# A change to a kernel

A Trainium2 kernel in raw Bass. Each change is traced through the code before it is run; then its result is given, and at the end why.

## The inputs

From the reference program:

~~~python
D_MODEL = 1024
BATCH = 1
SEQ = 1024
DEPTH = 1
GRID_W = 64
CTX_LEN = 256
RWKV_WIDTH = 512
RWKV_HEAD = 64
RWKV_HEADS = RWKV_WIDTH // RWKV_HEAD
DECAY_LORA = 32
AAA_LORA = 32
GATE_LORA = 96
DIFF_WIDTH = D_MODEL - RWKV_WIDTH
DIFF_HEAD = 64
DIFF_HEADS = DIFF_WIDTH // (2 * DIFF_HEAD)
D_FF = 2816
CONV_W = 3
Q_BLOCK = 128
ROPE_THETA = 10000.0
NORM_EPS = 1e-6
LN_X_EPS = 64e-5
SUBLN_EPS = 1e-5
ATTN_SCALE = DIFF_HEAD ** -0.5
RWKV_SPLITS = (RWKV_WIDTH, 2 * RWKV_WIDTH, 3 * RWKV_WIDTH,
               3 * RWKV_WIDTH + DECAY_LORA, 3 * RWKV_WIDTH + DECAY_LORA + AAA_LORA)
RWKV_COLS = 3 * RWKV_WIDTH + DECAY_LORA + AAA_LORA + GATE_LORA
DIFF_QK = DIFF_HEADS * 2 * DIFF_HEAD
DIFF_V = DIFF_HEADS * 2 * DIFF_HEAD
IN_COLS = RWKV_COLS + 2 * DIFF_QK + DIFF_V
DEPTH_2 = 2
N_META = 16
N_MIXERS = 2
N_CONV_LAYERS = (DEPTH_2 + 1) // 2
N_GLA_LAYERS = DEPTH_2 // 2
DN_ALPHA = (2 * DEPTH_2) ** 0.25
DN_BETA = (8 * DEPTH_2) ** -0.25
LN_EPS = 1e-5
RMS_EPS = 1e-6
def setup_inputs(seed=0):
    out = dict(first_inputs(seed))
    for name, value in second_inputs(seed + 1).items():
        if name != "x":
            out[name + "_2"] = value
    return out
def setup_inputs(seed=0):
    import zlib
    import numpy as np
    out = dict(_drawn_inputs(seed))
    spreads = {}
    factors = {'g_pre_mix': 2.872,
     'g_post_mix': 3.077,
     'g_pre_ffn': 2.941,
     'g_post_ffn': 3.453,
     'w2_fwd': 7.788,
     'a0_fwd': 8.0,
     'w2_bwd': 8.0,
     'a0_bwd': 8.0,
     'ln_x_w': 5.985,
     'ln_x_b': 8.0,
     'lam_k1': 3.397,
     'lam_q2': 8.0,
     'subln_w': 4.074,
     'ffn_conv_b': 4.678,
     'conv_b_in_2': 8.0,
     'conv_b_dw_2': 8.0,
     'conv_norm_g_2': 8.0,
     'conv_norm_b_2': 8.0,
     'conv_b_out_2': 3.739,
     'gla_b_a_2': 8.0,
     'gla_norm_g_2': 8.0}
    for name, (base, spread) in spreads.items():
        noise = np.random.default_rng([zlib.crc32(name.encode()), seed]).standard_normal(out[name].shape)
        drawn = base * np.exp(spread * noise) if base else spread * noise
        out[name] = jnp.asarray(drawn.astype(out[name].dtype))
    for name, factor in factors.items():
        out[name] = (out[name] * factor).astype(out[name].dtype)
    return out
~~~

## The kernel

This version passes the check below. Parts that the changes do not touch are left out, as marked.

~~~python
from contextlib import ExitStack
from concourse import mybir
F32 = mybir.dt.float32
I32 = mybir.dt.int32
ALU = mybir.AluOpType
ACT = mybir.ActivationFunctionType
AX = mybir.AxisListType
P = 128
BANK = 512
D = 1024
KD = D // P
SEQ, CTX, META = 1024, 256, 16
# ... lines 13 to 19 left out
ALL = CTX + SEQ
# ... lines 21 to 32 left out
RSPANS = ((0, CTX), (CTX, CTX + 512), (CTX + 512, ALL))
# ... lines 34 to 36 left out
    def then_inc(self, sem, by):
        return self
class Engine:
    def __init__(self, engine=None):
        self.e, self.covered = engine, {}
    def wait_ge(self, sem, value):
        if self.e is not None and self.covered.get(sem.name, 0) < value:
            self.covered[sem.name] = value
            self.e.wait_ge(sem, value)
# ... lines 46 to 72 left out
    def reduce(self, out, a, op, negate=False):
        if self.e is None:
            return Unissued()
        return self.e.tensor_reduce(out, a, AX.X, op, negate=negate)
# ... lines 77 to 95 left out
        self.sem, self.step, self.n, self.total, self.at = sem, by, 0, 0, {}
        self.numbered = False
    def tick(self, *key):
        self.n += self.step
        if key:
            self.note(*key)
        return self.sem, self.step
# ... lines 103 to 105 left out
    def by(self, *key):
        return self.sem, self.at[key] if self.numbered else self.at.get(key, 0)
# ... lines 108 to 121 left out
        before, self.held[self.turn] = self.held[self.turn], key
# ... lines 123 to 132 left out
        self.t, self.at, self.cols = tensor, 0, cols
    def take(self, n, **shape):
        n0, self.at = self.at, self.at + n
# ... lines 136 to 149 left out
class Kernel:
    def __init__(self, nc, io, ctx):
# ... lines 152 to 154 left out
        self.ps = ctx.enter_context(nc.psum_tensor("psum_all", [P, 8 * BANK], F32))
# ... lines 156 to 158 left out
        self.bank = self.slots([self.ps[:, i * BANK:(i + 1) * BANK] for i in range(8)])
    def new_signal(self, name, by=1):
# ... lines 161 to 175 left out
def load_block(K, sy, key, w, c0, n, k0=0, k=KD):
# ... lines 177 to 182 left out
def open_block(K, eng, key, n, k=KD):
# ... lines 184 to 186 left out
    bank, ended = (ring or K.bank).take(*key)
# ... lines 188 to 214 left out
def opening_memory(K):
    sb, io = K.sb, K.io
    K.w_at = sb.at
    sb.take(3 * SLOT)
    K.weights = K.slots([sb.view(K.w_at + i * SLOT, SLOT) for i in range(3)])
    K.ident, K.ones = sb.take(P), sb.take(P)
    K.zero, K.spare = sb.view(42000, P), sb.view(42200, P * 7, m=7)
    K.staging = [sb.view(40000 + i * P, P) for i in range(7)]
    K.before_at = sb.at
    K.before, K.upto = sb.take(P), sb.take(P)
    K.later_at = sb.at
    K.later, K.from_ = sb.take(P), sb.take(P)
    K.level = {"upper": sb.take(P * 7, m=7), "lower": sb.take(P * 7, m=7)}
    K.heads = sb.take(P)
    K.groups = parameter_groups(io)
    total = sum(n for g in K.groups for _, _, n, _ in g)
    K.par = sb.take(total)
    K.col, K.par_at, K.group_at, at = {}, {}, [], 0
# ... lines 233 to 238 left out
    K.silu_c = sb.take(16).rearrange("p (k two) -> p k two", two=2)
    K.mod, K.modc = sb.take(48), sb.take(16)
    K.gs1, K.gs1c = sb.take(KD), sb.take(KD)
    K.hT_at = sb.at
    K.hT = sb.take(KD * ALL, k=KD)
    raw_at = 26200
    assert sb.at <= raw_at
    K.raw = sb.view(raw_at, 3 * 4 * D).rearrange("p (g i d) -> p g i d", g=3, i=4)
    K.raw_stat, K.raw_junk = sb.view(38500, 10), sb.view(38520, D)
    K.mod_row = [sb.view(43200 + i * 512, 512) for i in range(2)]
    K.silu_wide = sb.view(44300, KD * 32, k=KD)
    K.pick = sb.view(44560, 2)
    x = io["x"][0].rearrange("(i p) d -> p i d", p=P)
    cx = io["ctx"][0].rearrange("(i p) d -> p i d", p=P)
    K.row_groups = [(cx, 0, 2, 0), (x, 0, 4, CTX), (x, 4, 4, CTX + 512)]
# ... lines 254 to 292 left out
def opening_scalar(K, se):
# ... lines 294 to 314 left out
    for g, (_, _, n, col) in enumerate(K.row_groups):
# ... lines 316 to 321 left out
    for j in range(1, KD, 2):
        se.wait_ge(*O.s.by("turned", j))
        for a, b, scale, shift in ((CTX, ALL, K.gs1, K.mod), (0, CTX, K.gs1c, K.modc)):
            x = K.hT[:, j, a:b]
            se.activation(x, x, ACT.Identity, scale=scale[:, j:j + 1], bias=shift[:, j:j + 1]).then_inc(*O.s.tick("first_norm", j, a))
def opening_vector(K, ve):
    O = K.opening
    V = O.v
# ... lines 330 to 338 left out
    ve.reduce(K.pick, K.ident.rearrange("p (g n) -> p n g", n=32)[:, 0:2, :], ALU.add).then_inc(*V.tick("pick"))
    params(0)
    def scaled(g):
# ... lines 342 to 345 left out
        ve.ts(stat, stat, 1.0 / D, ALU.mult, 1e-6, ALU.add).then_inc(*V.tick("mean", g))
# ... lines 347 to 367 left out
        _, _, n, col = K.row_groups[g]
# ... lines 369 to 393 left out
    for j in range(0, KD, 2):
        for a, b, scale, shift in ((CTX, ALL, K.gs1, K.mod), (0, CTX, K.gs1c, K.modc)):
# ... lines 396 to 403 left out
        bank = open_bank(K, te, "params", g)
# ... lines 405 to 407 left out
        bank = open_bank(K, te, "mod", block)
# ... lines 409 to 415 left out
        bank = open_bank(K, te, "mod_turned", block)
# ... lines 417 to 449 left out
def attention_memory(K):
    sb = K.sb
    K.yd_at = sb.at
    K.ydT = sb.take(4 * SEQ, h=4)
    K.q, K.k = sb.take(4 * SEQ, h=4), sb.take(4 * ALL, h=4)
    K.v = sb.take(10 * DIFF, i=10)
    at = sb.at
    K.cos, K.sin = sb.take(SEQ), sb.take(SEQ)
    K.rot = [sb.take(BANK), sb.take(BANK)]
    sb.at = at
    K.lam = sb.take(8)
    K.p0, K.p1 = [sb.take(ALL) for _ in range(3)], [sb.take(ALL) for _ in range(2)]
    K.pT = sb.take(ALL)
    K.stats = sb.take(4 * 16)
    K.ssq = sb.take(32)
    K.sq_junk = sb.take(P)
    K.o_rows = K.ydT.rearrange("p h (i e) -> p h i e", e=P)
    K.scores = [K.ps[:, 0:ALL], K.ps[:, ALL:2 * ALL]]
    K.turn_bank = {0: K.ps[:, 6 * BANK:7 * BANK], 4: K.ps[:, 7 * BANK:8 * BANK], 8: K.ps[:, 5 * BANK:5 * BANK + 256]}
    K.weigh_bank = K.ps[:, 5 * BANK + 256:5 * BANK + 384]
    K.score_done = K.new_signal("softmax_score_done")
    K.yd_dram = K.nc.dram_tensor("yd_spill", (P, 4, SEQ), F32).ap()
    sb.at = K.yd_at
# ... lines 473 to 481 left out
        return hT[:, k, CTX + a:CTX + b]
    w = open_block(K, te, ("q",), 512)
    for j in range(4):
        for s, (a, b) in enumerate(SPANS[:2]):
            bank = open_bank(K, te, "q", j, s)
            product(te, bank, lambda k: w[:, k, j * P:(j + 1) * P], lambda k: rows(k, a, b),
                    KD).then_inc(*H.t.tick("q", j, s))
    K.weights.end(("q",), H.t.now())
    for e in (K.opening.v, K.opening.s):
        te.wait_ge(*e.final())
    w = open_block(K, te, ("k",), 512)
    for j in range(4):
        for s, (a, b) in enumerate(SPANS):
            bank = open_bank(K, te, "k", j, s)
            product(te, bank[:, 0:b - a], lambda k: w[:, k, j * P:(j + 1) * P], lambda k: hT[:, k, a:b],
                    KD).then_inc(*H.t.tick("k", j, s))
    K.weights.end(("k",), H.t.now())
    w = open_block(K, te, ("v",), 512)
    for i in range(10):
        bank = open_bank(K, te, "v", i)
        product(te, bank, lambda k: hT[:, k, i * P:(i + 1) * P], lambda k: w[:, k, :], KD).then_inc(*H.t.tick("v", i))
    K.weights.end(("v",), H.t.now())
def heads_scalar(K, se):
    H = K.heads_
    for s in K.opening.ends():
        se.wait_ge(*s)
    for name, to in (("rope_cos", K.cos), ("rope_sin", K.sin)):
        se.dma_start(to, K.io[name]).then_inc(*K.dma("rope").tick())
    def turned(n):
        for half in range(2):
            x, rot, _ = rope_views(K, n, half)
            if n >= 4:
                se.wait_ge(*H.v.by("k", n - 4))
            se.wait_ge(*H.s.by("qk", n))
            if n:
                se.wait_ge(*H.v.by("rope", n - 1, half))
            for at in range(0, P, 64):
                se.activation(rot[at:at + 32, :], x[at + 32:at + 64, :], ACT.Copy, scale=-1.0).then_inc(*H.s.tick())
                se.activation(rot[at + 32:at + 64, :], x[at:at + 32, :], ACT.Copy).then_inc(*H.s.tick("rope", n, half))
    for j in range(4):
        for s in range(2):
            se.wait_ge(*H.t.by("q", j, s))
            se.activation(K.q[:, j, s * 512:(s + 1) * 512], K.bank.view("q", j, s), ACT.Copy,
                          scale=HEAD ** -0.5).then_inc(*H.s.tick("qk", j))
            K.bank.end(("q", j, s), H.s.now())
    for j in range(4):
        a, b = SPANS[1]
        se.wait_ge(*H.t.by("k", j, 1))
        se.activation(K.k[:, j, a:b], K.bank.view("k", j, 1), ACT.Copy).then_inc(*H.s.tick("qk", 4 + j))
        K.bank.end(("k", j, 1), H.s.now())
        turned(j)
    for i in range(10):
        se.wait_ge(*H.t.by("v", i))
        se.activation(K.v[:, i, :], K.bank.view("v", i), ACT.Copy).then_inc(*H.s.tick())
        K.bank.end(("v", i), H.s.now())
        if i < 4:
            turned(4 + i)
def heads_vector(K, ve):
    H = K.heads_
    for s in K.opening.ends():
        ve.wait_ge(*s)
    def rope(n):
        ve.wait_ge(*K.dma("rope").final())
        for half in range(2):
            x, rot, cols = rope_views(K, n, half)
            ve.wait_ge(*H.s.by("rope", n, half))
            ve.tt(rot, rot, K.sin[:, cols], ALU.mult).then_inc(*H.v.tick())
            ve.tt(x, x, K.cos[:, cols], ALU.mult).then_inc(*H.v.tick())
            ve.wait_ge(*H.v.now())
            ve.tt(x, x, rot, ALU.add).then_inc(*H.v.tick("rope", n, half))
    for j in range(4):
        for s in (0, 2):
            a, b = SPANS[s]
            ve.wait_ge(*H.t.by("k", j, s))
            ve.copy(K.k[:, j, a:b], K.bank.view("k", j, s)[:, 0:b - a]).then_inc(*H.v.tick("k", j))
            K.bank.end(("k", j, s), H.v.now())
        rope(j)
    for j in range(4):
        rope(4 + j)
def heads_sync(K, sy):
# ... lines 562 to 568 stand in the diff
    A, pT, v = K.softmax, K.pT, K.v
    for s in K.heads_.ends():
        te.wait_ge(*s)
    def scores(n):
        h, i = WORK[n]
        if n:
            te.wait_ge(*A.s.by("exp", n - 1, 0))
            te.wait_ge(*A.s.by("exp", n - 1, 1))
        for part, (m, a, b) in SCORES.items():
            rows = slice(m * HEAD, (m + 1) * HEAD)
            if part == "C":
                te.wait_ge(*K.score_done.by(n, "D"))
            te.matmul(K.scores[m][:, a:b], K.q[rows, h, i * P:(i + 1) * P],
                      K.k[rows, h, a:b]).then_inc(*K.score_done.tick(n, part))
    def turns(n):
        te.wait_ge(*A.v.by("combined", n))
        for g, bank in K.turn_bank.items():
            w = min(4, 10 - g)
            if n:
                te.wait_ge(*A.s.by("turned", n - 1, g))
            for kk in range(w):
                done = te.transpose(bank[:, kk * P:(kk + 1) * P], K.p0[n % 3][:, (g + kk) * P:(g + kk + 1) * P], K.ident)
            done.then_inc(*A.t.tick("turns", n, g))
    def weigh(n):
        h, i = WORK[n]
        te.wait_ge(*(A.s.by("weighed", n - 1) if n else A.s.by("lam_exp")))
        te.wait_ge(*A.s.by("turned", n, 8))
        product(te, K.weigh_bank, lambda kk: pT[:, kk * P:(kk + 1) * P], lambda kk: v[:, kk, h * P:(h + 1) * P],
                10).then_inc(*A.t.tick("weigh", n))
    last = len(WORK) - 1
    for n in range(last + 3):
        if n <= last:
            scores(n)
        if n == 0:
            te.wait_ge(*A.v.by("lam_products"))
            te.matmul(K.weigh_bank[:, 0:2], K.ones, K.lam[:, 0:2]).then_inc(*A.t.tick("lam"))
        if n > 2:
            weigh(n - 3)
        if n > 1:
            turns(n - 2)
        if n == last + 1:
            te.wait_ge(*A.s.by("exp", last, 0))
            te.wait_ge(*A.s.by("exp", last, 1))
            K.bank.turn = -1
            for x in range(5):
                turn_head(K, te, *divmod(x, 2))
def turn_head(K, te, h, g):
    A = K.softmax
    te.wait_ge(*A.v.by("normed", h, g))
    bank = open_bank(K, te, "yd", h, g)
    for i in range(4):
        done = te.transpose(bank[:, i * P:(i + 1) * P], K.o_rows[:, h, 4 * g + i, :], K.ident)
    done.then_inc(*A.t.tick("yd", h, g))
def last_weigh(K, te):
    A, n = K.softmax, len(WORK) - 1
    te.wait_ge(*A.s.by("weighed", n - 1))
    te.wait_ge(*A.s.by("turned", n, 8))
    product(te, K.weigh_bank, lambda kk: K.pT[:, kk * P:(kk + 1) * P], lambda kk: K.v[:, kk, 3 * P:4 * P],
            10).then_inc(*A.t.tick("weigh", n))
def softmax_vector(K, ve):
    A = K.softmax
    V = A.v
    for s in K.heads_.ends():
        ve.wait_ge(*s)
    lam, prod, neg_lam = K.lam, K.lam[:, 0:2], K.lam[:, 4:5]
    pair = lambda n: K.par[:, K.par_at[n]:K.par_at[n] + 2]
    ve.tt(prod, pair("lam_q1"), pair("lam_k1"), ALU.mult).then_inc(*V.tick("lam_products"))
    def negative_lam():
        ve.wait_ge(*A.s.by("lam_exp"))
        ve.tt(neg_lam, lam[:, 3:4], lam[:, 2:3], ALU.subtract).then_inc(*V.tick())
        ve.wait_ge(*V.now())
# ... lines 640 to 653 stand in the diff
        ve.wait_ge(*A.s.by("exp", n, 1))
        if n >= 4:
            ve.wait_ge(*A.s.by("weighed", n - 4))
        ve.recip(s_[:, 10:12], s_[:, 8:10]).then_inc(*V.tick())
        ve.wait_ge(*V.now())
        ve.stt(s_[:, 12:13], s_[:, 11:12], neg_lam, s_[:, 8:9], ALU.mult, ALU.mult).then_inc(*V.tick())
        ve.wait_ge(*V.now())
        ve.stt(K.p0[n % 3], K.p1[n % 2], s_[:, 12:13], K.p0[n % 3], ALU.mult, ALU.add).then_inc(*V.tick("combined", n))
    def head_mean(h):
        ssq = K.ssq[:, h * NT:(h + 1) * NT]
        ve.wait_ge(*A.s.by("squared", 8 * h + 7))
        ve.ts(ssq, ssq, 1.0 / P, ALU.mult, 1e-5, ALU.add).then_inc(*V.tick("mean_square", h))
    def head_rows(h, g):
        ssq = K.ssq[:, h * NT:(h + 1) * NT]
        if g == 0:
            ve.wait_ge(*A.s.by("root", h))
            ve.recip(ssq, ssq).then_inc(*V.tick())
            ve.wait_ge(*V.now())
        for i in range(4 * g, 4 * g + 4):
            o = K.o_rows[:, h, i, :]
            ve.ts(o, o, ssq[:, i:i + 1], ALU.mult).then_inc(*V.tick("normed", h, g))
    def head_out(h, g):
        ve.wait_ge(*A.t.by("yd", h, g))
        ve.ts(K.q[:, h, g * 512:(g + 1) * 512], K.bank.view("yd", h, g), K.col["subln_w"], ALU.mult, 1.0 - LAM_INIT,
              ALU.mult).then_inc(*V.tick())
        K.bank.end(("yd", h, g), V.now())
    for n in range(len(WORK) + 1):
        h, step = (n - 12) // 8, (n - 12) % 8
        if n < len(WORK):
            tops(n)
        if n == 1:
            negative_lam()
            ve.wait_ge(*V.now())
        if n:
            combine(n - 1)
        if h >= 0 and step == 0:
            head_mean(h)
        if h >= 0 and step in (1, 2):
            head_rows(h, step - 1)
    for x in range(6):
        head_out(*divmod(x, 2))
    head_mean(3)
    for g in range(2):
        head_rows(3, g)
    for g in range(2):
        head_out(3, g)
def softmax_scalar(K, se):
    A = K.softmax
    S = A.s
    for s in K.heads_.ends():
        se.wait_ge(*s)
    se.wait_ge(*A.t.by("lam"))
    se.activation(K.lam[:, 2:4], K.weigh_bank[:, 0:2], ACT.Exp).then_inc(*S.tick("lam_exp"))
    def exp(n, m):
        s_ = softmax_stats(K, n)
        se.wait_ge(*A.v.by("top", n, m))
        if m == 0 and n >= 3:
            se.wait_ge(*A.t.by("turns", n - 3, 8))
        if m == 1 and n >= 2:
            se.wait_ge(*A.v.by("combined", n - 2))
        to = K.p1[n % 2] if m else K.p0[n % 3]
        se.activation(to, K.scores[m], ACT.Exp, bias=s_[:, 6 + m:7 + m], accum=s_[:, 8 + m:9 + m]).then_inc(*S.tick("exp", n, m))
    def turned(n):
        if n:
            se.wait_ge(*A.t.by("weigh", n - 1))
        for g, bank in K.turn_bank.items():
            w = min(4, 10 - g)
            se.wait_ge(*A.t.by("turns", n, g))
            se.activation(K.pT[:, g * P:(g + w) * P], bank, ACT.Copy).then_inc(*S.tick("turned", n, g))
    def weighed(n):
        h, i = WORK[n]
        o = K.o_rows[:, h, i, :]
        se.wait_ge(*A.t.by("weigh", n))
        if n + 1 < len(WORK):
            se.wait_ge(*A.t.by("turns", n + 1, 8))
        se.activation(o, K.weigh_bank, ACT.Copy, scale=softmax_stats(K, n)[:, 10:11]).then_inc(*S.tick("weighed", n))
        se.wait_ge(*S.now())
        se.activation(K.sq_junk, o, ACT.Square, accum=K.ssq[:, h * NT + i:h * NT + i + 1]).then_inc(*S.tick("squared", n))
    def head_root(h):
        ssq = K.ssq[:, h * NT:(h + 1) * NT]
# ... lines 734 to 753 left out
def project_memory(K):
    sb = K.sb
    K.vht = sb.take(20 * 256, i=20, j=4)
    K.wa, K.gl = sb.take(ALL), sb.take(SEQ)
    K.rkv = sb.take(8 * ALL, j=4, w=2)
    K.rk_pair = [K.rkv[:, 0], K.rkv[:, 1]]
    K.rwkv_keep = sb.at - 4 * ALL
    K.vfeats = K.rkv[:, 2:4].rearrange("p j w t -> p (j w) t")
    K.raws = K.slots([sb.take(ALL + 3) for _ in range(2)])
    at = K.rwkv_keep + 4 * ALL + 3 * LANE
    K.chunk_mask = [sb.view(at + 256 * d, 256) for d in range(2)]
    K.half_level = [sb.view(at + 512 + 384 * d, 384, m=6) for d in range(2)]
    K.reset = sb.view(K.before_at, 256)
    K.half_ident, K.minus_ident = sb.view(K.later_at, 64), sb.view(K.later_at + 64, 64)
    K.mod_acc = sb.view(at - 512, 512)
    K.rw_blocks = K.slots([K.weights.views[1], K.weights.views[0]])
    K.mod_blocks = K.slots(K.weights.views[2:3])
    K.rk_dram = K.nc.dram_tensor("rk_spill", (P, 2, 2, ALL), F32).ap()
# ... lines 772 to 785 left out
        bank = open_bank(K, te, "mod_sum", block)
# ... lines 787 to 793 left out
        bank = open_bank(K, te, name, s)
        product(te, bank[0:m, 0:b - a], lambda k: w[:, k, c0:c0 + m], lambda k: hT[:, k, a:b],
                KD).then_inc(*J.t.tick(name, s))
    K.bank.turn = -1
# ... lines 798 to 808 left out
    for n, (part, j) in enumerate(PROJECTED):
# ... lines 810 to 847 left out
    for n, (part, j) in enumerate(PROJECTED):
# ... lines 849 to 862 left out
        for at, n, to in pieces:
# ... lines 864 to 893 left out
    for n, (part, j) in enumerate(PROJECTED):
# ... lines 895 to 905 left out
def project_pool(K, ge):
# ... lines 907 to 909 left out
    for raw in K.raws.views:
        for n in (0, CTX + 1, ALL + 2):
# ... lines 912 to 971 left out
NC, C = 20, 64
# ... lines 973 to 1007 left out
        for part in range(5):
# ... lines 1009 to 1069 left out
    for name, (_, _, after) in steps.items():
# ... lines 1071 to 1085 left out
    free, orders, ready = {"t": 0, "v": 0, "s": 0}, {"t": [], "v": [], "s": []}, {"t": [], "v": [], "s": []}
# ... lines 1087 to 1131 left out
def scan_memory(K):
    sb = K.sb
    sb.at = K.w_at
    K.yacc = sb.take(16 * 256, i=16, j=4)
    K.kk = sb.take(ALL)
    K.lora = sb.take(2 * RW, d=2)
    K.g2 = sb.take(RW)
    K.state = [sb.take(C) for _ in range(2)]
    K.kept, K.used = sb.take(C), [sb.take(C) for _ in range(2)]
    K.bonus = sb.take(16 * 4, i=16)
    K.omka, K.rkh = sb.take(4), sb.take(4)
    K.key_norm = sb.take(20)
    K.gains = [sb.take(3 * NC) for _ in range(2)]
    K.turn_level = [[sb.take(4 * C, u=4) for _ in SCAN_LEVELS] for _ in range(2)]
    def lane_memory(*takes):
        a, t, de = (take() for take in takes)
        return {"A": a.rearrange("p (u x) -> p u x", u=4), "T": t.rearrange("p (u x) -> p u x", u=4), "DE": de,
                "D": de[:, 0:256].rearrange("p (u x) -> p u x", u=4), "E": de[:, 256:512].rearrange("p (u x) -> p u x", u=4)}
    def factor_memory():
        return (sb.take(2 * ALL).rearrange("p (n two t) -> p n two t", two=2, t=C), sb.take(ALL, i=NC), sb.take(ALL, i=NC))
    split = [sb.take(1024), sb.take(1024)]
    assert sb.at <= K.w_at + 3 * SLOT
    sb.at = K.hT_at
    K.work = [sb.take(ALL) for _ in range(4)]
    K.factors = [factor_memory()]
    assert sb.at <= K.hT_at + KD * ALL
    sb.at = K.rwkv_keep
    K.factors.append(factor_memory())
    big = lambda: sb.take(1024)
    K.lanes = [lane_memory(big, big, lambda: sb.take(512)) for _ in range(3)]
    sb.at += 2 * 256 + 2 * 384
    K.lanes.append(lane_memory(lambda: split[0], lambda: split[1], lambda: sb.take(512)))
    K.first_inverse = [K.level["lower"][:, 2 * d:2 * d + 2, :].rearrange("p m (u x) -> p (m u) x", u=2) for d in range(2)]
    K.scan_bank = K.slots([K.ps[:, i * BANK:(i + 1) * BANK] for i in range(4)])
    K.scan_bank.ended = K.bank.ended
    K.used_bank, K.state_bank = K.ps[:, 4 * BANK:4 * BANK + C], K.ps[:, 5 * BANK:5 * BANK + C]
    K.out_bank = K.slots([K.ps[:, i * BANK:i * BANK + 4 * C] for i in (6, 7)])
    K.order = scan_orders()
# ... lines 1170 to 1184 left out
def scan_tensor(K, te):
    N = K.scan
    T, V, S = N.t, N.v, N.s
# ... lines 1188 to 1190 left out
        K.scan_bank.held[n] = K.bank.held[n]
    def open_scan(*key):
        return open_bank(K, te, *key, ring=K.scan_bank)
    for kind, *at in K.order["t"]:
# ... lines 1195 to 1258 left out
        elif kind == "level_y":
# ... lines 1260 to 1263 left out
            for u in range(4):
                for rows in HALVES:
                    done = te.matmul(bank[rows, u * C:(u + 1) * C], g["A"][rows, u, 0:64], g["D"][rows, u, :])
            done.then_inc(*T.tick("level_y", gi, li))
        elif kind == "level_de":
# ... lines 1269 to 1271 left out
            turn, old = K.turn_level[d][li - 1], K.first_inverse[d] if li == 1 else g["E"]
# ... lines 1273 to 1281 left out
        elif kind == "solve":
# ... lines 1283 to 1286 left out
            for u in range(4):
                for rows in HALVES:
                    done = te.matmul(bank[rows, u * C:(u + 1) * C], g["T"][rows, u, 0:64], g["E"][rows, u, :])
            done.then_inc(*T.tick("solve", gi))
        elif kind == "take":
# ... lines 1292 to 1304 left out
            for rows in HALVES:
                done = te.matmul(K.used_bank[rows], g["E"][rows, ci, :], g["T"][rows, ci, 64:128], True, first)
# ... lines 1307 to 1333 left out
def scan_vector(K, ve):
    N = K.scan
    T, V, S, G = N.t, N.v, N.s, N.g
# ... lines 1337 to 1346 left out
    for kind, *at in K.order["v"]:
# ... lines 1348 to 1484 left out
        elif kind == "mirror":
            gi, li = at
            g, d = K.lanes[gi % LANES], STREAMS[GROUPS[gi][0]][1]
            if li == 0:
                ve.wait_ge(*V.by("first", gi))
                ve.transpose(g["D"], K.first_inverse[d]).then_inc(*V.tick("mirror", gi, li))
            else:
                ve.wait_ge(*S.by("de_out", gi, li))
                ve.transpose(g["E"], g["D"]).then_inc(*V.tick("mirror", gi, li))
# ... lines 1494 to 1525 left out
def scan_scalar(K, se):
    N = K.scan
    T, V, S = N.t, N.v, N.s
# ... lines 1529 to 1531 left out
    for kind, *at in K.order["s"]:
# ... lines 1533 to 1587 left out
        elif kind == "de_out":
            gi, li = at
            to = "D" if li < SCAN_LEVELS[-1] else "E"
# ... lines 1591 to 1623 left out
    V = K.scan.v
# ... lines 1625 to 1630 left out
    sb.at = K.hT_at
    K.yrT = sb.take(4 * SEQ, j=4)
    at = K.rwkv_keep + 200
    sb.at = at + 8192
    K.lnw, K.lnb = sb.take(256), sb.take(256)
    stat = sb.take(128)
    K.y_mean, K.y_var = stat[:, 0:64], stat[:, 64:128]
    K.bv = sb.take(4096, i=16, j=4)
    K.mix_gain = sb.take(KD)
    K.y_sq = sb.t[:, at:at + 4096].rearrange("p (g f) -> p g f", f=HEAD)
    K.gateT = sb.view(at + 4096, 4 * SEQ, j=4)
    K.y_heads = K.yacc.rearrange("p n j f -> p (n j) f")
# ... lines 1643 to 1653 left out
def scanout_norm(K, ve, half):
    Q, g, n = K.scanout, y_groups(half), slice(*PIECES[half])
    blocks = n.stop - n.start
    V = Q.v
# ... lines 1658 to 1661 left out
    ve.reduce(mean, y, ALU.add).then_inc(*V.tick())
# ... lines 1663 to 1667 left out
    ve.reduce(var, sq, ALU.add).then_inc(*V.tick())
# ... lines 1669 to 1700 left out
        both = K.io[n].rearrange("o (j h f) -> o h j f", h=2, f=HEAD)
# ... lines 1702 to 1736 left out
        bank = open_bank(K, te, "y_turned", half, j)
# ... lines 1738 to 1742 left out
def mix_memory(K):
    sb = K.sb
    sb.at = K.hT_at + 4 * SEQ
    K.ydT2 = sb.take(4 * SEQ, h=4)
    K.h2T_at = K.hT_at + KF * L2
    K.mix_y = sb.take(NT * D, i=NT)
    K.row1 = sb.take(D)
    K.mix_diag = sb.take(512)
    K.mix_ssq = sb.take(3 * NT)
    K.mix_junk = sb.take(512)
    K.gs2 = sb.take(KD)
    K.mix_rows = K.slots([sb.take(D) for _ in range(3)])
    assert sb.at <= K.h2T_at
    K.h2T = sb.view(K.h2T_at, KD * SEQ, k=KD)
    K.x1_dram = K.nc.dram_tensor("x1_spill", (P, NT, D), F32).ap()
# ... lines 1758 to 1760 left out
        bank = open_bank(K, te, name, half)
# ... lines 1762 to 1801 left out
def mix_vector(K, ve):
    M = K.mix
    V = M.v
# ... lines 1805 to 1816 left out
    for i in range(NT):
# ... lines 1818 to 1829 left out
        ve.ts(r, r, 1.0 / D, ALU.mult, 1e-6, ALU.add).then_inc(*V.tick("mean", i))
# ... lines 1831 to 1841 left out
        ve.ts(r, r, 1.0 / D, ALU.mult, 1e-6, ALU.add).then_inc(*V.tick("x1_mean", i))
# ... lines 1843 to 1850 left out
    S = M.s
# ... lines 1852 to 1902 left out
    sb.at = K.hT_at
    K.hid = sb.take(KF * L2, k=KF)
    assert sb.at <= K.h2T_at
    sb.at = K.h2T_at + KD * SEQ
    K.up_raws = [sb.take(SEQ + 2) for _ in range(2)]
    K.cv, K.cg = sb.take(SEQ), sb.take(SEQ)
    K.up_part, K.hid_stage = sb.take(512), sb.take(SEQ)
# ... lines 1910 to 2074 left out
def down_memory(K):
    sb = K.sb
    K.down_y = sb.view(K.h2T_at, NT * D, i=NT)
    sb.at = K.h2T_at + KD * SEQ
    K.down_rows = K.slots([sb.take(D) for _ in range(2)])
    K.row2, small = sb.take(D), sb.take(D)
# ... lines 2081 to 2083 left out
    K.x2_dram = K.nc.dram_tensor("x2_spill", (P, NT, D), F32).ap()
# ... lines 2085 to 2135 left out
def down_vector(K, ve):
# ... lines 2137 to 2157 left out
    for i in range(NT):
# ... lines 2159 to 2164 left out
        ve.ts(r, r, 1.0 / D, ALU.mult, 1e-6, ALU.add).then_inc(*V.tick("mean", i))
# ... lines 2166 to 2235 left out
def conformer_memory(K):
# ... lines 2237 to 2245 left out
    K.conf_rows = K.slots([sb.take(D) for _ in range(3)])
    K.brow, K.grow, K.lrow = (sb.take(D) for _ in range(3))
    K.ln_stat = sb.take(64)
    K.conf_banks = K.slots([K.ps[:, i * BANK:(i + 1) * BANK] for i in range(5)])
    K.conf_banks.ended = K.bank.ended
    K.conf_out_banks = K.slots([K.ps[:, i * BANK:(i + 1) * BANK] for i in range(8)])
    K.conf_out_banks.ended = K.bank.ended
    K.sums = [K.ps[:, (5 + s) * BANK:(5 + s) * BANK + b - a] for s, (a, b) in enumerate(SP2)]
# ... lines 2254 to 2256 left out
    K.h1_dram = K.nc.dram_tensor("h1_spill", (P, NT, D), F32).ap()
# ... lines 2258 to 2262 left out
def load_glu(K, sy, j):
# ... lines 2264 to 2268 left out
    for part in range(2):
        c0 = (1 - part) * D + j * P
# ... lines 2271 to 2400 left out
def conformer_vector(K, ve):
# ... lines 2402 to 2465 left out
    def scale(n):
# ... lines 2467 to 2469 left out
        ve.ts(rs, K.conf_out_banks.view("variance", n)[:, 0:b - a], 1.0 / (32 * D), ALU.mult, 1e-5,
# ... lines 2471 to 2526 left out
def conformer_scalar(K, se):
# ... lines 2528 to 2569 left out
    def sums(i):
# ... lines 2571 to 2573 left out
        se.activation(K.conf_mean[:, a:b], K.sums[s][:, a - SP2[s][0]:b - SP2[s][0]], ACT.Copy,
                      scale=1.0 / (32 * D)).then_inc(*S.tick("sums", i))
# ... lines 2576 to 2643 left out
def conformer_sync(K, sy):
    w_in = K.io["conv_w_in_2"][0]
    for j in range(2, KD):
        if j > 2:
            load_glu(K, sy, j)
        if 2 <= j < 7 and j % 2 == 0:
            load_block(K, sy, ("z", (j - 2) // 2), w_in, 2 * D + (j - 2) * P, 256)
    load_block(K, sy, ("z", 3), w_in, 2 * D + 6 * P, 256)
# ... lines 2652 to 2703 left out
def gla_memory(K):
# ... lines 2705 to 2725 left out
    K.gla_x = K.slots([sb.view(rows_at + i * D, D) for i in range(3)])
    K.grow2, K.lrow2 = sb.view(norm_at, D), sb.view(norm_at + D, D)
# ... lines 2728 to 3112 left out
def gla_sync(K, sy):
# ... lines 3114 to 3124 left out
    for part, key in ((slice(4, 8), ("gate", 1)), (slice(0, 4), ("gate", GH - 1))):
        for s in K.gla_weights.ended.get(key, []):
            sy.wait_ge(*s)
        sy.dma_start(views[1][:, part, :], w_out[:, part, 512:D]).then_inc(*K.dma("gla_out_1").tick())
# ... lines 3129 to 3221 left out
def kernel(**inputs):
# ... lines 3223 to 3232 left out
    io["out"] = nc.dram_tensor("out_y", (1, SEQ, D), F32, kind="ExternalOutput").ap()
# ... lines 3234 to 3236 left out
~~~

## The check

Each version is built for the chip and then run in the instruction-level simulator with its race detector on. The run must end, and the outputs must be finite and agree with the reference within bounds. A version can fail by a data race, a semaphore race, a deadlock, NaN or inf, wrong values, a read of memory that it has not written, or a refusal by the build. The simulator fills memory that was never written with NaN and refuses most reads of bytes that still belong to an earlier tile.

## Change 1, to the kernel above

~~~diff
--- before.py
+++ after.py
@@ -562,7 +562,7 @@
     for n, name in enumerate("qkv"):
         load_block(K, sy, (name,), K.io["w_in"][0], RWKV_COLS + n * DIFF, DIFF)
 SCORES = {"D": (1, 0, 256), "A": (0, 0, 512), "E": (1, 256, 768), "C": (0, 1024, ALL), "F": (1, 768, ALL), "B": (0, 512, 1024)}
-TOPS = (("A", "A", 3), ("E", "E", 0), ("D", "C", 1), ("C", "C", 4), ("F", "F", 2), ("B", "B", 5))
+TOPS = (("A", 0, 512, 0, 1), ("C", 1024, 1536, 2, 2), ("F", 1536, 2560, 4, 1), ("B", 512, 1024, 1, 1))
 def softmax_stats(K, n):
     return K.stats[:, 16 * (n % 4):16 * (n % 4) + 16]
 def softmax_tensor(K, te):
@@ -640,14 +640,13 @@
         ve.ts(neg_lam, neg_lam, -LAM_INIT, ALU.add).then_inc(*V.tick())
     def tops(n):
         s_ = softmax_stats(K, n)
-        for part, written, col in TOPS:
-            m, a, b = SCORES[part]
-            ve.wait_ge(*K.score_done.by(n, written))
-            ve.reduce(s_[:, col:col + 1], K.scores[m][:, a:b], ALU.max).then_inc(*V.tick())
+        for part, a, b, col, n_ in TOPS:
+            ve.wait_ge(*K.score_done.by(n, part))
+            ve.reduce(s_[:, col:col + n_], K.ps[:, a:b].rearrange("p (m t) -> p m t", m=n_), ALU.max).then_inc(*V.tick())
             if part in "FB":
-                at = 3 - 3 * m
+                m = int(part == "F")
                 ve.wait_ge(*V.now())
-                ve.reduce(s_[:, 6 + m:7 + m], s_[:, at:at + 3], ALU.max, negate=True).then_inc(*V.tick("top", n, m))
+                ve.reduce(s_[:, 6 + m:7 + m], s_[:, 3 * m:3 * m + 2 + (m == 0)], ALU.max, negate=True).then_inc(*V.tick("top", n, m))
     def combine(n):
         s_ = softmax_stats(K, n)
         ve.wait_ge(*A.s.by("exp", n, 0))
~~~

### Trace

1. The diff, hunk by hunk.
 - `TOPS`: six entries (part, written, col) become four entries (part, a, b, col, n_), with absolute PSUM columns. Touches score banks 0 to 4 and stats columns 0 to 4.
 - `tops(n)`, loop head: the wait is keyed by `part`. The reduce reads `K.ps[:, a:b]` viewed as `p m t` and writes `n_` stats columns.
 - `tops(n)`, final reduces: `m = int(part == "F")`. The input is `s_[:, 3 * m:3 * m + 2 + (m == 0)]` and the output is still `s_[:, 6 + m:7 + m]`.

2. Where the scores lie. `K.scores = [K.ps[:, 0:ALL], K.ps[:, ALL:2 * ALL]]` with ALL = 256 + 1024 = 1280, so m=0 is ps 0:1280 and m=1 is ps 1280:2560. With BANK = 512:
 - D: ps 1280:1536, upper half of bank 2.
 - A: 0:512, bank 0.
 - E: 1536:2048, bank 3.
 - C: 1024:1280, lower half of bank 2.
 - F: 2048:2560, bank 4.
 - B: 512:1024, bank 1.

3. Do the new intervals cover exactly the same elements?
 - "A" reads 0:512 into column 0, which is A.
 - "C" reads 1024:1536 with m=2, so t=256. Its first half 1024:1280 is C into column 2, and its second half 1280:1536 is D into column 3.
 - "F" reads 1536:2560 with m=1, which is E plus F into column 4.
 - "B" reads 512:1024 into column 1.
 
 Map 0 gets columns {0,1,2} = A, B, C, covering 0:1280. Map 1 gets columns {3,4} = D, E+F, covering 1280:2560. Nothing is missed and nothing crosses maps.

4. Do the final slices match? For part "F", m=1: `3:3+2+0` = 3:5, columns 3 and 4. For part "B", m=0: `0:0+2+1` = 0:3, columns 0, 1, 2. Column 5 is no longer written. Neither slice reads it, and printed reads of stats elsewhere use only 6 to 12 (`bias=s_[:, 6 + m:7 + m]`, accumulators 8 and 9, then 10 to 12). The never-written suspicion ends there for every printed reader.

5. Shapes. For n_=2 the input is [128,2,256] and the output [128,2], with the reduce over the last axis. The opening does the same with `ve.reduce(K.pick, K.ident.rearrange(...)[:, 0:2, :], ALU.add)`, where two columns receive a three-dimensional view. For n_=1 the input is [128,1,512] or [128,1,1024] and the output [128,1]. Element counts agree: one output per remaining index. The partition step is untouched, and inner steps stay inside the 4096-column row of `psum_all`.

6. Is a read of 1024 fp32 across banks 3 and 4 legal on VectorE? The one-bank limit belongs to a matmul's output. The Trainium skill's advanced-details page states that TRN2 can read several PSUM banks with one instruction. The Exp already reads 1280 columns from `K.scores[m]`. There is one PSUM tensor input, the output is fp32 in SBUF, and max needs no accumulation precision. Legal.

7. Are all written parts awaited? Tensor order per n is D, A, E, C, F, B, each with `.then_inc(*K.score_done.tick(n, part))` on one semaphore, step 1.
 - n=0: D=1, A=2, E=3, C=4, F=5, B=6. The new waits are A≥2, C≥4, F≥5, B≥6.
 - n=5: base 30, waits 32, 34, 35, 36.
 - n=31 (four heads by eight blocks): base 186, waits 188, 190, 191, 192.
 
 The C reduce needs C and D: count 4 includes D, and the tensor queue itself holds C behind `K.score_done.by(n, "D")`. The F reduce needs E (3) and F (5). Matmuls use row halves 0:64 and 64:128 and may overlap. The Trainium skill's TensorE page says MATMULs still start and complete in program order, so count 5 means E has landed. The removed explicit wait for E is subsumed by the larger value.

8. Does `Engine.wait_ge` drop a needed wait? It skips only when `covered >= value`. Values rise 2, 4, 5, 6, 8, and so on, so each one is issued. Tensor cannot put the next n's increments on the semaphore early, because scores(n+1) waits for both exps of n.

9. Bank collisions, TensorE against VectorE. Collisions go by bank and quadrant.
 - While the A reduce reads bank 0, tensor may write E (bank 3), C (2), F (4), B (1).
 - The C reduce reads bank 2 after both bank-2 writers are done; F and B remain, in banks 4 and 1.
 - The F reduce reads banks 3 and 4 after count 5; only B, bank 1, can be running.
 - The B reduce reads bank 1 after count 6.
 
 Would an early start on E be lost to the change? Yes, but only as time. Turns and weigh use banks 5 to 7.

10. VectorE against ScalarE. exp(n,1) reads ps 1280:2560, banks 2, 3 and 4, after top(n,1). That tick follows the A, C and F reduces on the vector count, so no vector read of banks 2 to 4 is outstanding. The remaining vector reduce, B, reads bank 1. exp(n,0) reads banks 0 to 2 after top(n,0), the last vector operation of tops(n). Had the C entry come after "F" there would be a collision in bank 2; the printed order puts it before.

11. Reuse for the next map. Tensor waits `A.s.by("exp", n - 1, 0)` and `(…, 1)` before D of n. Each exp waited for its top, and the later of the two tops, top(n,0), comes after every score read. The first `turn_head`, which reuses the low banks after the last map, sits behind `exp` of `last` for both m. Both chains also cover the widened reads.

12. Read-after-write in the stats. Before each final reduce stands `ve.wait_ge(*V.now())`. For "F" it covers columns 3 (C reduce) and 4 (F reduce). For "B" it covers 0, 1 and 2. The wait is needed, since a same-engine read-after-write is not safe by the pipeline flush alone, and it is present.

13. Reuse of a stats slot, n and n+4. The wait in tops at n+1 covers the final reads of n, so columns 0 to 4 are free by n+4. Columns 6 and 7 are read by exp(n); combine(n) waits for both exps before tops(n+4) is issued on the same queue. At n=4, combine(2) comes before tops(4) but so does tops(3) then combine(2); is combine(0) already issued? The loop runs tops(1), combine(0), tops(2), combine(1), so yes.

14. Counter changes. Vector ticks per tops fall from eight to six. Consumers use keys such as `by("top", n, m)` and `by("combined", n)`, or computed counts such as `now()`, so no literal value is stale in the printed lines. "top" keys are noted in order (n,1) then (n,0), as before.

15. Deadlock. The C, F and B waits depend on scores(n) only, and scores(n) depends on exp(n-1). exp(n-1) depends on top(n-1) and older turns or combines. The change adds no edge back to tops(n).

16. Weighing. No fault was found in coverage, order, banks or shapes. The riskiest new access is the 1536:2560 reduce, which takes E without its own wait. It is closed by `ve.wait_ge(*K.score_done.by(n, part))` with part "F", since count 5 includes E and both banks have no later writer before the exps. The forecast is that the version passes. The small remaining doubt is the size-one `m` view and unseen users of `TOPS`.

Verdict before the run: it passes the check (chance of passing: 95 in 100).

### Result

The version passed the check. It also gave the right result on a Trainium2 chip.

## Why change 1 passed

A near version failed with a data race:

~~~text
PsumBankConflict: PSUM bank conflict (core 0): Activation READ(psum_all) and the earlier DVE READ(psum_all) both use PSUM bank 2, partitions 0-31, and nothing orders them: the earlier instruction is DVE instruction #122 and engine Activation is only synchronized with DVE instructions through #121.
Prior Instruction I-15482 : DVE TensorReduce wait:S[softmax_score_done]>=6 out=[dt.float32@sbuf_all_set+52082:[[53200, 128], [1, 1]]] in=[dt.float32@psum_all_set+512:[[4096, 128], [1, 768]]] op=AluOpType.max axis=AxisListType.X negate=False  update:S[softmax_vector_done]++1
[cut]
~~~

From that version to this one:

~~~diff
--- before.py
+++ after.py
@@ -563,5 +563,5 @@
         load_block(K, sy, (name,), K.io["w_in"][0], RWKV_COLS + n * DIFF, DIFF)
 SCORES = {"D": (1, 0, 256), "A": (0, 0, 512), "E": (1, 256, 768), "C": (0, 1024, ALL), "F": (1, 768, ALL), "B": (0, 512, 1024)}
-TOPS = ((0, 0, 512, "A"), (1, 0, 768, "C"), (1, 768, ALL, "F"), (0, 512, ALL, "B"))
+TOPS = (("A", 0, 512, 0, 1), ("C", 1024, 1536, 2, 2), ("F", 1536, 2560, 4, 1), ("B", 512, 1024, 1, 1))
 def softmax_stats(K, n):
     return K.stats[:, 16 * (n % 4):16 * (n % 4) + 16]
@@ -641,11 +641,11 @@
     def tops(n):
         s_ = softmax_stats(K, n)
-        for m, a, b, written in TOPS:
-            col = 2 * m + (a > 0)
-            ve.wait_ge(*K.score_done.by(n, written))
-            ve.reduce(s_[:, col:col + 1], K.scores[m][:, a:b], ALU.max).then_inc(*V.tick())
-            if a:
+        for part, a, b, col, n_ in TOPS:
+            ve.wait_ge(*K.score_done.by(n, part))
+            ve.reduce(s_[:, col:col + n_], K.ps[:, a:b].rearrange("p (m t) -> p m t", m=n_), ALU.max).then_inc(*V.tick())
+            if part in "FB":
+                m = int(part == "F")
                 ve.wait_ge(*V.now())
-                ve.reduce(s_[:, 6 + m:7 + m], s_[:, 2 * m:2 * m + 2], ALU.max, negate=True).then_inc(*V.tick("top", n, m))
+                ve.reduce(s_[:, 6 + m:7 + m], s_[:, 3 * m:3 * m + 2 + (m == 0)], ALU.max, negate=True).then_inc(*V.tick("top", n, m))
     def combine(n):
         s_ = softmax_stats(K, n)
~~~

The easiest break was bank 2, which holds C (ps 1024:1280, map 0) and D (1280:1536, map 1). `exp(n, 1)` reads `K.scores[1]`, banks 2 to 4, as soon as `se.wait_ge(*A.v.by("top", n, m))` is met for m=1. The vector queue may still be working on map 0 then.

The entry `("C", 1024, 1536, 2, 2)` stands before "F". It reduces all of bank 2 into columns 2 and 3 before the "F" branch ticks "top" for m=1. What remains, `("B", 512, 1024, 1, 1)`, reads bank 1 only.

The near version ended with `(0, 512, ALL, "B")`: 768 columns from 512, banks 1 and 2, issued after top(n,1). The message prints that operand, `psum_all_set+512` with `[1, 768]`, waiting for `softmax_score_done` >= 6, the B value at n=0. Activation was synchronised only through DVE #121, while the reduce is #122. The Activation read is likely `exp(0, 1)`; the message does not name it.

The deciding rule, that two engines must not use one bank and quadrant unordered, reads against reads included, is in the message and the Trainium skill's PSUM page. Coverage stays whole: columns 0:3 are A, B, C and 3:5 are D, E+F. E has no wait of its own; F's count of 5 covers it, since matmuls complete in program order.

The trace in hindsight. The forecast was right. Step 10 decided it: exp(n,1) reads banks 2, 3 and 4 after top(n,1), and "the remaining vector reduce, B, reads bank 1". Its remark that a C entry after "F" would collide in bank 2 describes the same kind of fault as the near version's; that exact order was not run.

Recounted: waits 2, 4, 5, 6 at n=0, 32, 34, 35, 36 at n=5, 188, 190, 191, 192 at n=31; vector ticks per `tops` eight before, six now.

The result settles the doubts about the size-one `m` view and unseen users of `TOPS`, as well as the reduce across banks 3 and 4, which also gave the right result on the chip. Step 11 leans partly on `open_bank`, whose body is left out, but the printed exp waits carry it.

To carry over. When PSUM reduces are merged or reordered around a signal that releases another engine, list the banks, not the columns, that each later read touches, and check that none is a bank the released engine reads; two reads of one bank count too.
